# A change to a kernel

A Trainium2 kernel in Tile. Each change is traced through the code before it is run; then its result is given, and at the end why.

## The inputs

From the reference program:

~~~python
D_MODEL = 2048
BATCH = 1
SEQ = 256
DEPTH = 2
CHUNK = 64
RET_HEADS = 8
RET_HEAD_DIM = D_MODEL // 16
RET_WIDTH = RET_HEADS * RET_HEAD_DIM
LRU_WIDTH = D_MODEL // 2
LRU_GROUPS = 16
LRU_GROUP_DIM = LRU_WIDTH // LRU_GROUPS
CONV_W = 4
LRU_C = 8.0
MIX_WIDTH = RET_WIDTH + LRU_WIDTH
IN_WIDTH = 4 * RET_WIDTH + 2 * LRU_WIDTH
D_FF = ((8 * D_MODEL // 3 + 255) // 256) * 256
ROPE_BASE = 10000.0
EPS = 1e-6
kernel_name = "hybrid_retention_rglru_swiglu"
_drawn_inputs = setup_inputs
def setup_inputs(seed: int = 0) -> dict:
    key = jax.random.key(seed)
    ks = jax.random.split(key, 20)
    f32 = jnp.float32
    def nrm(k, shape, scale):
        return jax.random.normal(k, shape, f32) * scale
    def gain(k, shape):
        return 1.0 + 0.02 * jax.random.normal(k, shape, f32)
    u = jax.random.uniform(ks[13], (DEPTH, LRU_WIDTH), f32, 0.9, 0.999)
    a0 = u ** (1.0 / LRU_C)
    lam = jnp.log(a0) - jnp.log1p(-a0)
    return {
        "x": nrm(ks[0], (BATCH, SEQ, D_MODEL), 1.0),
        "norm1_g": gain(ks[1], (DEPTH, D_MODEL)),
        "w_in": nrm(ks[2], (DEPTH, D_MODEL, IN_WIDTH), D_MODEL ** -0.5),
        "ret_gn_g": gain(ks[3], (DEPTH, RET_WIDTH)),
        "lru_conv_w": nrm(ks[4], (DEPTH, CONV_W, LRU_WIDTH), CONV_W ** -0.5),
        "lru_conv_b": nrm(ks[5], (DEPTH, LRU_WIDTH), 0.01),
        "lru_wa": nrm(ks[6], (DEPTH, LRU_GROUPS, LRU_GROUP_DIM, LRU_GROUP_DIM), LRU_GROUP_DIM ** -0.5),
        "lru_ba": nrm(ks[7], (DEPTH, LRU_WIDTH), 0.01),
        "lru_wx": nrm(ks[8], (DEPTH, LRU_GROUPS, LRU_GROUP_DIM, LRU_GROUP_DIM), LRU_GROUP_DIM ** -0.5),
        "lru_bx": nrm(ks[9], (DEPTH, LRU_WIDTH), 0.01),
        "lru_lambda": lam,
        "lru_norm_g": gain(ks[10], (DEPTH, LRU_WIDTH)),
        "w_out": nrm(ks[11], (DEPTH, MIX_WIDTH, D_MODEL), MIX_WIDTH ** -0.5),
        "norm2_g": gain(ks[12], (DEPTH, D_MODEL)),
        "ffn_w_gate": nrm(ks[14], (DEPTH, D_MODEL, D_FF), D_MODEL ** -0.5),
        "ffn_w_up": nrm(ks[15], (DEPTH, D_MODEL, D_FF), D_MODEL ** -0.5),
        "ffn_w_down": nrm(ks[16], (DEPTH, D_FF, D_MODEL), D_FF ** -0.5),
        "final_g": gain(ks[17], (D_MODEL,)),
    }
def setup_inputs(seed=0):
    import zlib
    import numpy as np
    out = dict(_drawn_inputs(seed))
    spreads = {}
    factors = {'ret_gn_g': 5.821,
     'lru_ba': 21.531,
     'lru_bx': 8.0,
     'lru_norm_g': 3.199,
     'norm2_g': 3.268,
     'final_g': 7.986}
    for name, (base, spread) in spreads.items():
        noise = np.random.default_rng([zlib.crc32(name.encode()), seed]).standard_normal(out[name].shape)
        drawn = base * np.exp(spread * noise) if base else spread * noise
        out[name] = __import__('jax').numpy.asarray(drawn.astype(out[name].dtype))
    for name, factor in factors.items():
        out[name] = (out[name] * factor).astype(out[name].dtype)
    return out
~~~

## The kernel

This version passes the check below. Lines that stand in the diff are not repeated here, as marked.

~~~python
import math
from contextlib import ExitStack
import numpy as np
import concourse.bass as bass
import concourse.tile as tile
from concourse import mybir
from concourse._compat import with_exitstack
from concourse.masks import make_identity
F32 = mybir.dt.float32
F32R = mybir.dt.float32r
AF = mybir.ActivationFunctionType
ALU = mybir.AluOpType
P = 128
T = 256
D = 2048
DEPTH = 2
KD = D // P
NH = 8
DK = 128
NL = 8
DFF = 5632
# ... lines 22 to 28 stand in the diff
    ("g1", DEPTH * KD),
    ("g2", DEPTH * KD),
    ("gn", DEPTH * NH),
    ("cw", DEPTH * 4 * NL),
    ("cb", DEPTH * NL),
    ("ba", DEPTH * NL),
    ("bx", DEPTH * NL),
    ("lam", DEPTH * NL),
    ("ng", DEPTH * NL),
    ("gf", KD),
):
    PARAMS[_name] = (_at, _n)
    _at += _n
NPAR = _at
class Ticks:
    def __init__(self):
        self.now = 0
        self.waiting = {}
    def after(self, n, fn):
        self.waiting.setdefault(self.now + n, []).append(fn)
    def tick(self):
        self.now += 1
        for fn in self.waiting.pop(self.now, []):
            fn()
    def drain(self):
        while self.waiting:
            self.tick()
class Unit:
    def __init__(self, src, width, blocks, done=None, begin=None):
        self.src, self.width, self.blocks = src, width, blocks
        self.done, self.begin = done, begin
        self.split_at = (0, 2)
@with_exitstack
def trunk(ctx: ExitStack, tc, a, out):
    nc = tc.nc
    pool = lambda name, bufs, **k: ctx.enter_context(tc.tile_pool(name=name, bufs=bufs, **k))
    const = pool("const", 1)
    raw_p = pool("raw", 4)
    hi_p = pool("whi", 3)
    lo_p = pool("wlo", 3)
    op_p = pool("ops", 32)
    one_p = pool("one", 1)
    two_p = pool("two", 2)
# ... lines 72 to 88 stand in the diff
    units = []
    st = {}
    def pair(x_ap, scale=None):
        t = op_p.tile([P, 2, T], F32R, tag="op", name="op")
        if scale is None:
            S.activation(out=t[:, 0, :], in_=x_ap, func=AF.Copy)
            V.tensor_tensor(out=t[:, 1, :], in0=x_ap, in1=t[:, 0, :].bitcast(F32), op=ALU.subtract)
        else:
            S.activation(out=t[:, 0, :], in_=x_ap, func=AF.Copy, scale=scale)
            V.scalar_tensor_tensor(
                out=t[:, 1, :], in0=x_ap, scalar=scale, in1=t[:, 0, :].bitcast(F32),
# ... lines 100 to 111 stand in the diff
            st[key] = two_p.tile([P, T], F32, tag="acc", name="acc")
            S.activation(out=st[key], in_=x_ap, func=AF.Square)
        else:
# ... lines 115 to 124 stand in the diff
        def block(i):
            ks = order[i : i + 4]
            def run():
                if i == 0:
# ... lines 129 to 153 stand in the diff
            G.dma_start(out=c["d"], in_=a["decay"][h])
# ... lines 155 to 180 stand in the diff
            G.tensor_tensor(out=ve, in0=ve, in1=mhalf, op=ALU.pow)
            c["mv"], c["rs"] = mv, ve
            tk.after(2, normed)
        def normed():
            on = one_p.tile([P, 2, DK], F32, tag="on", name="on")
            for j in range(2):
                V.tensor_scalar(
                    out=on[:, j, :], in0=c["o"][:, j * DK : (j + 1) * DK],
                    scalar1=c["mv"][:, j, 0:1], scalar2=c["rs"][:, j : j + 1],
# ... lines 190 to 210 stand in the diff
        def x_begin():
            c["w"] = one_p.tile([P, 2, P], F32, tag="gw", name="gw")
            G.dma_start(out=c["w"], in_=a["gates"][l, n])
            c["x"] = tmp("xb", T + 3)
# ... lines 215 to 221 stand in the diff
            for j in range(3):
                V.scalar_tensor_tensor(
# ... lines 224 to 310 stand in the diff
                            hold["ps"] = [big_ps.tile([P, 512], F32, tag="big", name="v_ps") for _ in range(2)]
                        w = slice(kk * 512, (kk + 1) * 512)
                        x2 = st["h1", k]
                        for j in range(2):
                            t = slice(j * P, (j + 1) * P)
                            ps = hold["ps"][j]
                            PE.matmul(ps, lhsT=x2[:, 0, t], rhs=u.hi[:, w], start=k == 0, stop=False)
# ... lines 318 to 361 stand in the diff
                    rest()
                    first_done()
                u.blocks.insert(3, held)
                u.split_at = (4, 4)
            res.append(u)
        for t, (f0, nf) in enumerate(THIRDS):
# ... lines 368 to 380 stand in the diff
            for n in range(KD):
                def done(ps, n=n, t=t):
                    residual(n, ps)
                    if t == len(THIRDS) - 1:
# ... lines 385 to 478 stand in the diff
    ang = (np.arange(T, dtype=f)[:, None] * inv[None, :]).astype(f)
    cos, sin = np.cos(ang).T.astype(f), np.sin(ang).T.astype(f)
    rot = np.stack([np.concatenate([cos, cos]), np.concatenate([sin, -sin])], axis=1)
    log_g = np.log1p(-np.exp2(-5.0 - np.arange(NH)))
    n = np.arange(T)
    d = np.exp(log_g[:, None, None] * np.abs(n[:, None] - n[None, :]))
    d = d * (n[:, None] // CHUNK <= n[None, :] // CHUNK) * DK ** -0.5
    decay = np.concatenate([d[:, 0:128, :], d[:, 128:256, 128:256]], axis=2)
    return np.ascontiguousarray(rot, dtype=f), np.ascontiguousarray(decay, dtype=f)
def _columns(w, k0=0, nk=None):
    L, K, N = w.shape
    w = w.reshape(L, K // P, P, N // P, P)[:, k0 : (k0 + nk if nk else None)]
    w = w.transpose(0, 3, 2, 1, 4)
    return np.ascontiguousarray(w).reshape(L, N // P, P, -1)
def _lay_out(i):
    i = {k: np.asarray(v) for k, v in i.items()}
    a = {}
    a["x"] = np.ascontiguousarray(i["x"][0].reshape(T, KD, P).transpose(2, 1, 0))
    w = i["w_in"]
    R = NH * DK
    a["w_in"] = _columns(np.concatenate([w[:, :, : 2 * R], w[:, :, 3 * R :]], axis=2))
    v = w[:, :, 2 * R : 3 * R].reshape(DEPTH, 4, 4, P, 2, 512)
    a["w_v"] = np.ascontiguousarray(v.transpose(0, 4, 1, 3, 2, 5)).reshape(DEPTH, 2, 4, P, 2048)
    a["w_out"] = _columns(i["w_out"])
    a["w_gate"] = _columns(i["ffn_w_gate"])
    a["w_up"] = _columns(i["ffn_w_up"])
    for t, (f0, nf) in enumerate(THIRDS):
        a[f"w_down{t}"] = _columns(i["ffn_w_down"], f0, nf)
    g = np.zeros((DEPTH, NL, P, 2, P), np.float32)
    for j, name in enumerate(("lru_wa", "lru_wx")):
        for s in range(2):
            e = slice(64 * s, 64 * s + 64)
            g[:, :, e, j, e] = i[name][:, s::2]
    a["gates"] = g
    cols = {
        "g1": i["norm1_g"], "g2": i["norm2_g"], "gn": i["ret_gn_g"], "cw": i["lru_conv_w"],
        "cb": i["lru_conv_b"], "ba": i["lru_ba"], "bx": i["lru_bx"], "lam": i["lru_lambda"],
        "ng": i["lru_norm_g"], "gf": i["final_g"],
    }
    a["par"] = np.ascontiguousarray(np.concatenate([cols[k].reshape(-1, P) for k in PARAMS]).T)
    a["rot"], a["decay"] = _tables()
    return a
def kernel(**inputs):
    import concourse.bacc as bacc
    from concourse.bass_utils import run_bass_kernel_spmd
    nc = bacc.Bacc("TRN2", target_bir_lowering=False, num_devices=1)
    arrays = {f"in_{k}_dram": v for k, v in _lay_out(inputs).items()}
    aps = {
        k[3:-5]: nc.dram_tensor(k, v.shape, mybir.dt.from_np(v.dtype), kind="ExternalInput").ap()
        for k, v in arrays.items()
    }
    out = nc.dram_tensor("out_dram", (P, KD, T), F32, kind="ExternalOutput").ap()
    with tile.TileContext(nc) as tc:
        trunk(tc, aps, out)
    r = run_bass_kernel_spmd(nc, [arrays], core_ids=[0])
    got = np.asarray(r.results[0]["out_dram"])
    return np.ascontiguousarray(got.transpose(2, 1, 0)).reshape(1, T, D)
~~~

## The check

Each version is built for the chip and then run in the instruction-level simulator with its race detector on. The run must end, and the outputs must be finite and agree with the reference within bounds. A version can fail by a data race, a semaphore race, a deadlock, NaN or inf, wrong values, a read of memory that it has not written, or a refusal by the build. The simulator fills memory that was never written with NaN and refuses most reads of bytes that still belong to an earlier tile. Tile gives a tile its slot at its first write; tiles of one tag take their slots in the order in which the code first writes them, while other ready work may be reordered; a deadlock over slots is found when the kernel is built.

## Change 1, to the kernel above

~~~diff
--- before.py
+++ after.py
@@ -22,7 +22,8 @@
 NF = DFF // P
 CHUNK = 64
 EPS = 1e-6
-THIRDS = [(0, 16), (16, 16), (32, 12)]
+THIRDS = [(0, 16), (16, 14), (30, 14)]
+GELU = math.sqrt(2.0 / math.pi)
 PARAMS = {}
 _at = 0
 for _name, _n in (
@@ -72,17 +73,19 @@
     big_ps = pool("big", 4, space=bass.MemoryType.PSUM)
     sm_ps = pool("sm", 4, space=bass.MemoryType.PSUM)
     V, S, G, PE = nc.vector, nc.scalar, nc.gpsimd, nc.tensor
+    TWO = {"mix", "sg", "low", "z", "la", "lw", "lg"}
     def tmp(tag, n=T, dtype=F32):
-        pool = two_p if tag in ("mix", "sg") else one_p
-        return pool.tile([P, n], dtype, tag=tag, name=tag)
+        return (two_p if tag in TWO else one_p).tile([P, n], dtype, tag=tag, name=tag)
+    def small():
+        return sm_ps.tile([P, 512], F32, tag="sm", name="sm_ps")
     par = const.tile([P, NPAR], F32, name="par")
     rot = const.tile([P, 2, T], F32, name="rot")
     ones = const.tile([P, P], F32, name="ones")
     ident = const.tile([P, P], F32, name="ident")
-    eps = const.tile([P, 1], F32, name="eps")
     mhalf = const.tile([P, 2], F32, name="mhalf")
-    n8sp = const.tile([P, DEPTH * NL], F32, name="n8sp")
-    X = [const.tile([P, T], F32, name=f"x{k}") for k in range(KD)]
+    n4sp = const.tile([P, DEPTH * NL], F32, name="n4sp")
+    hb = const.tile([P, 2, DEPTH * NL], F32, name="hb")
+    X = const.tile([P, KD, T], F32, name="x")
     def col(name, i):
         return par[:, PARAMS[name][0] + i : PARAMS[name][0] + i + 1]
     tk = Ticks()
@@ -100,12 +103,27 @@
                 op0=ALU.mult, op1=ALU.subtract,
             )
         return t
-    def inv_rms(acc, n, key):
-        ps = sm_ps.tile([P, 512], F32, tag="sm", name="ssum")
-        PE.matmul(ps[:, :T], lhsT=ones, rhs=acc, start=True, stop=True)
+    def sums(parts, n, key):
+        ps = small()
+        for j in range(2):
+            for i, x in enumerate(parts):
+                PE.matmul(ps[:, j : j + 1], lhsT=x[:, j * P : (j + 1) * P], rhs=ones[:, 0:1],
+                          start=i == 0, stop=i == len(parts) - 1)
+        rc = two_p.tile([P, 2], F32, tag="rc", name="rc")
+        V.tensor_scalar(out=rc, in0=ps[:, 0:2], scalar1=1.0 / n, scalar2=EPS, op0=ALU.mult, op1=ALU.add)
+        G.tensor_tensor(out=rc, in0=rc, in1=mhalf, op=ALU.pow)
+        st[key + "c"] = rc
+    def spread(key):
+        dg = two_p.tile([P, 2, P], F32, tag="dg", name="dg")
+        ps = small()
+        for j in range(2):
+            V.tensor_scalar(out=dg[:, j, :], in0=ident, scalar1=st[key + "c"][:, j : j + 1], scalar2=None, op0=ALU.mult)
+        for j in range(2):
+            PE.matmul(ps[:, j * P : (j + 1) * P], lhsT=ones, rhs=dg[:, j, :], start=True, stop=True)
+        return ps[:, :T]
+    def rows(key):
         rs = two_p.tile([P, T], F32, tag="rs", name="rs")
-        S.activation(out=rs, in_=ps[:, :T], func=AF.Sqrt, scale=1.0 / n, bias=eps)
-        V.reciprocal(out=rs, in_=rs)
+        S.activation(out=rs, in_=spread(key), func=AF.Copy)
         st[key] = rs
     def accumulate(key, x_ap, first):
         if first:
@@ -115,10 +133,11 @@
             sq = tmp("sq")
             S.activation(out=sq, in_=x_ap, func=AF.Square)
             V.tensor_tensor(out=st[key], in0=st[key], in1=sq, op=ALU.add)
-    def mm3(ps, whi, wlo, x2, start, stop):
-        PE.matmul(ps, lhsT=whi, rhs=x2[:, 0, :], start=start, stop=False)
-        PE.matmul(ps, lhsT=whi, rhs=x2[:, 1, :], start=False, stop=False)
-        PE.matmul(ps, lhsT=wlo, rhs=x2[:, 0, :], start=False, stop=stop)
+    def joined_halves(ps):
+        low, z = tmp("low"), tmp("z")
+        S.activation(out=low, in_=ps[:, T : 2 * T], func=AF.Copy)
+        V.tensor_tensor(out=z, in0=ps[:, 0:T], in1=low, op=ALU.add)
+        return z
     def column_unit(src, n_k, operand, done, begin=None, order=None):
         u = Unit(src, n_k * P, [], begin=begin)
         order = order or list(range(n_k))
@@ -129,25 +148,32 @@
                     u.ps = big_ps.tile([P, 512], F32, tag="big", name="acc_ps")
                 for k in ks:
                     w = slice(k * P, (k + 1) * P)
-                    mm3(u.ps[:, :T], u.hi[:, w], u.lo[:, w], operand(k), k == order[0], k == order[-1])
+                    x2 = operand(k)
+                    PE.matmul(u.ps, lhsT=u.hi[:, w], rhs=x2.rearrange("p a t -> p (a t)"),
+                              start=k == order[0], stop=False)
+                    PE.matmul(u.ps[:, T : 2 * T], lhsT=u.lo[:, w], rhs=x2[:, 0, :],
+                              start=False, stop=k == order[-1])
             return run
         u.blocks += [block(i) for i in range(0, n_k, 4)]
-        u.done = (lambda: done(u.ps[:, :T])) if done else None
+        u.done = lambda: done(u.ps)
         return u
     def rotary(ps, name):
+        z = joined_halves(ps)
         t, u, o = tmp("rt"), tmp("ru"), tmp(name)
         c, s = st["rot"][:, 0, :], st["rot"][:, 1, :]
-        V.tensor_tensor(out=t, in0=ps, in1=c, op=ALU.mult)
-        V.tensor_tensor(out=u[0:64], in0=ps[64:128], in1=s[64:128], op=ALU.mult)
-        V.tensor_tensor(out=u[64:128], in0=ps[0:64], in1=s[0:64], op=ALU.mult)
+        V.tensor_tensor(out=t, in0=z, in1=c, op=ALU.mult)
+        V.tensor_tensor(out=u[0:64], in0=z[64:128], in1=s[64:128], op=ALU.mult)
+        V.tensor_tensor(out=u[64:128], in0=z[0:64], in1=s[0:64], op=ALU.mult)
         V.tensor_tensor(out=o, in0=t, in1=u, op=ALU.add)
         return o
     def head(l, h):
         c = {}
         def g_done(ps):
+            z = joined_halves(ps)
+            V.tensor_tensor(out=z, in0=z, in1=st["rs"], op=ALU.mult)
             c["g"] = tmp("sg")
-            V.tensor_tensor(out=c["g"], in0=ps, in1=st["rs"], op=ALU.mult)
-            S.activation(out=c["g"], in_=c["g"], func=AF.Silu)
+            S.activation(out=c["g"], in_=z, func=AF.Tanh, scale=0.5)
+            V.scalar_tensor_tensor(out=c["g"], in0=c["g"], scalar=1.0, in1=z, op0=ALU.add, op1=ALU.mult)
             tk.after(1, turned)
         def q_done(ps):
             c["d"] = tmp("dec", 384)
@@ -155,26 +181,31 @@
             c["q"] = rotary(ps, "qT")
         def k_done(ps):
             c["k"] = rotary(ps, "kT")
-            tk.after(1, scores)
+            tk.after(3, scores)
         def scores():
-            ps = sm_ps.tile([P, 512], F32, tag="sm", name="sc_ps")
+            ps = small()
             PE.matmul(ps[:, 0:256], lhsT=c["k"][:, 0:128], rhs=c["q"], start=True, stop=True)
             PE.matmul(ps[:, 256:384], lhsT=c["k"][:, 128:256], rhs=c["q"][:, 128:256], start=True, stop=True)
+            c["s_ps"] = ps
+            tk.after(1, decayed)
+        def decayed():
             c["s"] = tmp("sT", 384)
-            V.tensor_tensor(out=c["s"], in0=ps[:, :384], in1=c["d"], op=ALU.mult)
+            V.tensor_tensor(out=c["s"], in0=c["s_ps"][:, :384], in1=c["d"], op=ALU.mult)
             tk.after(2, weighted)
         def weighted():
             v = st["v"]
             e = slice(h * DK, (h + 1) * DK)
-            ps = sm_ps.tile([P, 512], F32, tag="sm", name="o_ps")
+            ps = small()
             PE.matmul(ps[:, 0:128], lhsT=c["s"][:, 0:128], rhs=v[:, 0, e], start=True, stop=True)
             PE.matmul(ps[:, 128:256], lhsT=c["s"][:, 128:256], rhs=v[:, 0, e], start=True, stop=False)
             PE.matmul(ps[:, 128:256], lhsT=c["s"][:, 256:384], rhs=v[:, 1, e], start=False, stop=True)
             c["o"] = ps
+            tk.after(1, moments)
+        def moments():
             bn = two_p.tile([P, 2, 6], F32, tag="bn", name="bn")
             mv = two_p.tile([P, 2, 2], F32, tag="mv", name="mv")
             for j in range(2):
-                V.bn_stats(out=bn[:, j, :], in_=ps[:, j * DK : (j + 1) * DK])
+                V.bn_stats(out=bn[:, j, :], in_=c["o"][:, j * DK : (j + 1) * DK])
                 V.bn_aggr(out=mv[:, j, :], in_=bn[:, j, :])
             ve = two_p.tile([P, 2], F32, tag="ve", name="ve")
             G.tensor_scalar(out=ve, in0=mv[:, :, 1], scalar1=EPS, scalar2=None, op0=ALU.add)
@@ -190,21 +221,24 @@
                     op0=ALU.subtract, op1=ALU.mult,
                 )
             c["on"] = on
-            tk.after(1, turned)
+            tk.after(2, turned)
         def turned():
             if "g" not in c or "on" not in c or "turned" in c:
                 return
             c["turned"] = True
-            ps = sm_ps.tile([P, 512], F32, tag="sm", name="t_ps")
+            ps = small()
             for j in range(2):
                 PE.transpose(ps[:, j * P : (j + 1) * P], c["on"][:, j, :], ident)
+            c["t_ps"] = ps
+            tk.after(1, gated)
+        def gated():
             m = tmp("mix")
             V.scalar_tensor_tensor(
-                out=m, in0=ps[:, :T], scalar=col("gn", l * NH + h), in1=c["g"],
+                out=m, in0=c["t_ps"][:, :T], scalar=col("gn", l * NH + h), in1=c["g"],
                 op0=ALU.mult, op1=ALU.mult,
             )
-            st["mix", l, h] = pair(m)
-        return g_done, q_done, k_done
+            st["mix", l, h] = pair(m, 0.5)
+        return q_done, k_done, g_done
     def lru(l, n):
         c = {}
         i = l * NL + n
@@ -215,7 +249,8 @@
             G.memset(c["x"][:, 0:3], 0.0)
         def x_done(ps):
             x = c["x"]
-            V.tensor_tensor(out=x[:, 3 : T + 3], in0=ps, in1=st["rs"], op=ALU.mult)
+            z = joined_halves(ps)
+            V.tensor_tensor(out=x[:, 3 : T + 3], in0=z, in1=st["rs"], op=ALU.mult)
             xc = tmp("xc")
             w = lambda j: col("cw", (l * 4 + j) * NL + n)
             S.activation(out=xc, in_=x[:, 3 : T + 3], func=AF.Identity, scale=w(3), bias=col("cb", i))
@@ -224,87 +259,92 @@
                     out=xc, in0=x[:, j : j + T], scalar=w(j), in1=xc, op0=ALU.mult, op1=ALU.add
                 )
             c["xc"] = xc
-            tk.after(2, gates)
+            tk.after(4, gates)
         def gates():
-            ps = sm_ps.tile([P, 512], F32, tag="sm", name="g_ps")
+            ps = small()
             for j in range(2):
                 PE.matmul(ps[:, j * T : (j + 1) * T], lhsT=c["w"][:, j, :], rhs=c["xc"], start=True, stop=True)
-            r, g, at, sq = tmp("lr"), tmp("li"), tmp("la"), tmp("lq")
-            S.activation(out=r, in_=ps[:, 0:T], func=AF.Sigmoid, bias=col("ba", i))
-            S.activation(out=g, in_=ps[:, T : 2 * T], func=AF.Sigmoid, bias=col("bx", i))
-            S.activation(out=at, in_=r, func=AF.Exp, scale=n8sp[:, i : i + 1])
-            S.activation(out=r, in_=r, func=AF.Tanh, scale=n8sp[:, i : i + 1])
-            S.activation(out=sq, in_=at, func=AF.Square)
-            c.update(r=r, g=g, a=at, sq=sq)
+            c["g_ps"] = ps
+            tk.after(1, decays)
+        def decays():
+            r, g, at, tl, w = tmp("lr"), tmp("lg"), tmp("la"), tmp("lt"), tmp("lw")
+            n4 = n4sp[:, i : i + 1]
+            S.activation(out=r, in_=c["g_ps"][:, 0:T], func=AF.Tanh, scale=0.5, bias=hb[:, 0, i : i + 1])
+            S.activation(out=g, in_=c["g_ps"][:, T : 2 * T], func=AF.Tanh, scale=0.5, bias=hb[:, 1, i : i + 1])
+            S.activation(out=at, in_=r, func=AF.Exp, scale=n4, bias=n4)
+            S.activation(out=tl, in_=r, func=AF.Tanh, scale=n4, bias=n4)
+            S.activation(out=w, in_=at, func=AF.Square)
+            c.update(t=tl, g=g, a=at, w=w)
             tk.after(2, inputs)
         def inputs():
-            V.scalar_tensor_tensor(out=c["sq"], in0=c["sq"], scalar=1.0, in1=c["r"], op0=ALU.add, op1=ALU.mult)
-            S.activation(out=c["sq"], in_=c["sq"], func=AF.Sqrt, scale=-1.0)
-            V.tensor_tensor(out=c["g"], in0=c["g"], in1=c["xc"], op=ALU.mult)
-            tk.after(1, scan)
+            V.scalar_tensor_tensor(out=c["w"], in0=c["w"], scalar=1.0, in1=c["t"], op0=ALU.add, op1=ALU.mult)
+            V.scalar_tensor_tensor(out=c["g"], in0=c["g"], scalar=1.0, in1=c["xc"], op0=ALU.add, op1=ALU.mult)
+            st.setdefault(("lru", l, n // 2), []).append((c["w"], scan))
+            if n % 2:
+                tk.after(1, roots)
+        def roots():
+            for w, then in st["lru", l, n // 2]:
+                S.activation(out=w, in_=w, func=AF.Sqrt, scale=-0.25)
+            for w, then in st["lru", l, n // 2]:
+                tk.after(1, then)
         def scan():
-            V.tensor_tensor(out=c["g"], in0=c["g"], in1=c["sq"], op=ALU.mult)
-            V.tensor_tensor_scan(out=c["r"], data0=c["a"], data1=c["g"], initial=0.0, op0=ALU.mult, op1=ALU.add)
-            c["h"] = c["r"]
-            joined()
+            V.tensor_tensor(out=c["g"], in0=c["g"], in1=c["w"], op=ALU.mult)
+            h = tmp("lh")
+            V.tensor_tensor_scan(out=h, data0=c["a"], data1=c["g"], initial=0.0, op0=ALU.mult, op1=ALU.add)
+            y = st["y", l, n]
+            V.scalar_tensor_tensor(out=y, in0=h, scalar=0.5, in1=y, op0=ALU.mult, op1=ALU.mult)
+            accumulate(("ya", l), y, n == 0)
+            if n == NL - 1:
+                tk.after(2, lambda: sums([st["ya", l]], NL * P, "yr"))
+                tk.after(4, lambda: rows("yr"))
+                for k in range(NL):
+                    tk.after(6 + k, lambda k=k: scaled(k))
         def y_done(ps):
+            z = joined_halves(ps)
             y = one_p.tile([P, T], F32, tag=f"y{n}", name="y")
-            V.tensor_tensor(out=y, in0=ps, in1=st["rs"], op=ALU.mult)
-            S.activation(out=y, in_=y, func=AF.Gelu_apprx_tanh)
-            c["y"] = y
-            tk.after(1, joined)
-        def joined():
-            if "h" not in c or "y" not in c or "joined" in c:
-                return
-            c["joined"] = True
-            y = c["y"]
-            V.tensor_tensor(out=y, in0=c["h"], in1=y, op=ALU.mult)
-            accumulate(("ya", l), y, n == 0)
             st["y", l, n] = y
-            if n == NL - 1:
-                tk.after(2, lambda: inv_rms(st["ya", l], NL * P, ("yr", l)))
-                for k in range(NL):
-                    tk.after(4 + k, lambda k=k: scaled(k))
+            V.tensor_tensor(out=y, in0=z, in1=st["rs"], op=ALU.mult)
+            c["y2"] = tmp("y2")
+            S.activation(out=c["y2"], in_=y, func=AF.Square)
+            tk.after(1, cubic)
+        def cubic():
+            y2 = c["y2"]
+            V.tensor_scalar(out=y2, in0=y2, scalar1=0.044715, scalar2=1.0, op0=ALU.mult, op1=ALU.add)
+            V.tensor_tensor(out=y2, in0=y2, in1=st["y", l, n], op=ALU.mult)
+            S.activation(out=y2, in_=y2, func=AF.Tanh, scale=GELU)
+            tk.after(1, gelu)
+        def gelu():
+            y = st["y", l, n]
+            V.scalar_tensor_tensor(out=y, in0=c["y2"], scalar=1.0, in1=y, op0=ALU.add, op1=ALU.mult)
         def scaled(k):
             m = tmp("mix")
             V.scalar_tensor_tensor(
-                out=m, in0=st["y", l, k], scalar=col("ng", l * NL + k), in1=st["yr", l],
+                out=m, in0=st["y", l, k], scalar=col("ng", l * NL + k), in1=st["yr"],
                 op0=ALU.mult, op1=ALU.mult,
             )
             st["mix", l, NH + k] = pair(m)
         return x_begin, x_done, y_done
+    def residual(k, ps):
+        V.tensor_tensor(out=X[:, k, :], in0=ps[:, T : 2 * T], in1=X[:, k, :], op=ALU.add)
+        V.tensor_tensor(out=X[:, k, :], in0=ps[:, 0:T], in1=X[:, k, :], op=ALU.add)
     def after_residual(k, nxt, gains):
-        if nxt is not None:
-            st[nxt, k] = pair(X[k], gains(k))
-            accumulate("xa", X[k], k == 0)
-            if k == KD - 1:
-                tk.after(2, lambda: inv_rms(st["xa"], D, "rs"))
-        else:
-            accumulate("xa", X[k], k == 0)
-            S.activation(out=X[k], in_=X[k], func=AF.Copy, scale=gains(k))
-    def residual(k, ps):
-        V.tensor_tensor(out=X[k], in0=ps, in1=X[k], op=ALU.add)
-    def layer_head(l):
-        def rotation():
-            r = one_p.tile([P, 2, T], F32, tag="rotl", name="rotl")
-            for j in range(2):
-                V.tensor_tensor(out=r[:, j, :], in0=rot[:, j, :], in1=st["rs"], op=ALU.mult)
-            st["rot"] = r
-            ps = sm_ps.tile([P, 512], F32, tag="sm", name="rc_ps")
-            for j in range(2):
-                PE.matmul(ps[:, j : j + 1], lhsT=st["rs"][0:1, j * P : (j + 1) * P], rhs=ones[0:1, 0:1], start=True, stop=True)
-            rc = two_p.tile([P, 2], F32, tag="rc", name="rc")
-            V.tensor_copy(out=rc, in_=ps[:, 0:2])
-            st["rc"] = rc
-            st["v"] = one_p.tile([P, 2, NH * DK], F32, tag="v", name="v")
-        return rotation
+        accumulate("xa", X[:, k, :], k == 0)
+        st[nxt, k] = pair(X[:, k, :], gains(k))
+        if k == KD - 1:
+            tk.after(2, lambda: sums([st["xa"]], D, "rs"))
+            tk.after(4, lambda: rows("rs"))
+    def rotation():
+        r = one_p.tile([P, 2, T], F32, tag="rotl", name="rotl")
+        for j in range(2):
+            V.tensor_tensor(out=r[:, j, :], in0=rot[:, j, :], in1=st["rs"], op=ALU.mult)
+        st["rot"] = r
     def v_units(l):
         res = []
         for g in range(2):
             hold = {}
             for s in range(4):
                 u = Unit(a["w_v"][l, g, s], 2048, [])
-                def block(kk, u=u, s=s, hold=hold, g=g):
+                def block(kk, u=u, s=s, hold=hold):
                     def run():
                         k = s * 4 + kk
                         if k == 0:
@@ -318,44 +358,43 @@
                             PE.matmul(ps, lhsT=x2[:, 0, t], rhs=u.lo[:, w], start=False, stop=False)
                             PE.matmul(ps, lhsT=x2[:, 1, t], rhs=u.hi[:, w], start=False, stop=k == KD - 1)
                     return run
+                def evacuate(hold=hold, g=g):
+                    if g == 0:
+                        st["v"] = one_p.tile([P, 2, NH * DK], F32, tag="v", name="v")
+                    for j in range(2):
+                        S.activation(
+                            out=st["v"][:, j, g * 512 : (g + 1) * 512], in_=hold["ps"][j],
+                            func=AF.Copy, scale=st["rsc"][:, j : j + 1],
+                        )
                 u.blocks = [block(kk) for kk in range(4)]
                 if s == 3:
-                    def done(hold=hold, g=g):
-                        for j in range(2):
-                            S.activation(
-                                out=st["v"][:, j, g * 512 : (g + 1) * 512], in_=hold["ps"][j],
-                                func=AF.Copy, scale=st["rc"][:, j : j + 1],
-                            )
-                    u.done = done
+                    u.done = lambda f=evacuate, g=g: tk.after(8, f) if g == 0 else f()
                 res.append(u)
         return res
+    REC_AFTER = [2, 3, 2, 3, 2, 3, 2]
     def layer_units(l):
         res = v_units(l)
-        rotation = layer_head(l)
-        res[0].begin = lambda: tk.after(5, rotation)
+        res[0].begin = lambda: tk.after(22, rotation)
         proj = lambda n, done, begin=None: column_unit(
             a["w_in"][l, n], KD, lambda k: st["h1", k], done, begin)
-        heads, rec = [], []
+        heads = []
         for h in range(NH):
-            g_done, q_done, k_done = head(l, h)
+            q_done, k_done, g_done = head(l, h)
             heads += [proj(h, q_done), proj(8 + h, k_done), proj(16 + h, g_done)]
+        heads[-4], heads[-3], heads[-2] = heads[-3], heads[-2], heads[-4]
         for n in range(NL):
             x_begin, x_done, y_done = lru(l, n)
-            rec.append([proj(24 + n, x_done, x_begin), proj(32 + n, y_done)])
-        for n in range(NL):
-            res += rec[n] + [heads.pop(0)]
-        res += heads
-        order = list(range(8, 16)) + list(range(8))
+            res += [proj(24 + n, x_done, x_begin), proj(32 + n, y_done)]
+            for _ in range(REC_AFTER[n] if n < NL - 1 else len(heads)):
+                res.append(heads.pop(0))
+        order = [0, 1, 2, 3, 4, 5, 6] + list(range(8, 16)) + [7]
         for n in range(KD):
             def done(ps, n=n):
                 residual(n, ps)
                 after_residual(n, "h2", lambda k: col("g2", l * KD + k))
-            u = column_unit(
-                a["w_out"][l, n], KD, lambda k: st["mix", l, k], done,
-                order=order,
-            )
+            u = column_unit(a["w_out"][l, n], KD, lambda k: st["mix", l, k], done, order=order)
             if n == 0:
-                first, rest, first_done = u, u.blocks.pop(), u.done
+                rest, first_done = u.blocks.pop(), u.done
                 u.done = None
             if n == 1:
                 def held(rest=rest, first_done=first_done):
@@ -368,13 +407,15 @@
             for f in range(f0, f0 + nf):
                 c = {}
                 def gate(ps, c=c):
+                    z = joined_halves(ps)
                     c["g"] = tmp("sg")
-                    V.tensor_tensor(out=c["g"], in0=ps, in1=st["rs"], op=ALU.mult)
-                    S.activation(out=c["g"], in_=c["g"], func=AF.Silu)
+                    V.tensor_tensor(out=z, in0=z, in1=st["rs"], op=ALU.mult)
+                    S.activation(out=c["g"], in_=z, func=AF.Silu)
                 def up(ps, c=c, f=f):
+                    z = joined_halves(ps)
                     m = tmp("mix")
-                    V.tensor_tensor(out=m, in0=ps, in1=st["rs"], op=ALU.mult)
-                    V.tensor_tensor(out=m, in0=m, in1=c["g"], op=ALU.mult)
+                    V.tensor_tensor(out=c["g"], in0=c["g"], in1=st["rs"], op=ALU.mult)
+                    V.tensor_tensor(out=m, in0=z, in1=c["g"], op=ALU.mult)
                     st["act", f] = pair(m)
                 res.append(column_unit(a["w_gate"][l, f], KD, lambda k: st["h2", k], gate))
                 res.append(column_unit(a["w_up"][l, f], KD, lambda k: st["h2", k], up))
@@ -385,94 +426,115 @@
                         if l + 1 < DEPTH:
                             after_residual(n, "h1", lambda k: col("g1", (l + 1) * KD + k))
                         else:
-                            after_residual(n, None, lambda k: col("gf", k))
+                            last(n)
                 res.append(column_unit(a[f"w_down{t}"][l, n], nf, lambda k, f0=f0: st["act", f0 + k], done))
         return res
+    def last(k):
+        if k < KD - 1:
+            accumulate("xa", X[:, k, :], k == 0)
+        else:
+            st["sq"] = tmp("sq")
+            V.tensor_tensor(out=st["sq"], in0=X[:, k, :], in1=X[:, k, :], op=ALU.mult)
+        S.activation(out=X[:, k, :], in_=X[:, k, :], func=AF.Copy, scale=col("gf", k))
     for l in range(DEPTH):
         units += layer_units(l)
-    AHEAD, SPLIT = 4, 2
-    def load(n):
+    AHEAD = 4
+    def load(n, parts=1):
         if n < len(units):
             u = units[n]
-            u.raw = raw_p.tile([P, 2048], F32, tag="raw", name="raw")
+            if not hasattr(u, "raw"):
+                u.raw = raw_p.tile([P, 2048], F32, tag="raw", name="raw")
             nc.sync.dma_start(out=u.raw[:, : u.width], in_=u.src)
-    def split(n, part):
+    def split(n, part, parts=2):
         if n >= len(units):
             return
         u = units[n]
         if part == 0:
             u.hi = hi_p.tile([P, 2048], F32R, tag="whi", name="whi")
             u.lo = lo_p.tile([P, 2048], F32R, tag="wlo", name="wlo")
-        w = slice(part * u.width // 2, (part + 1) * u.width // 2)
+        w = slice(part * u.width // parts, (part + 1) * u.width // parts)
         S.activation(out=u.hi[:, w], in_=u.raw[:, w], func=AF.Copy)
         V.tensor_tensor(out=u.lo[:, w], in0=u.raw[:, w], in1=u.hi[:, w].bitcast(F32), op=ALU.subtract)
+    i0, nl = PARAMS["lam"]
+    sp = [const.tile([P, nl], F32, name=f"sp{j}") for j in range(4)]
+    def softplus():
+        lam = par[:, i0 : i0 + nl]
+        V.tensor_scalar(out=sp[0], in0=lam, scalar1=-1.0, scalar2=None, op0=ALU.mult)
+        V.tensor_tensor(out=sp[1], in0=sp[0], in1=lam, op=ALU.max)
+        S.activation(out=sp[1], in_=sp[1], func=AF.Exp, scale=-1.0)
+        V.tensor_scalar(out=sp[2], in0=sp[1], scalar1=2.0, scalar2=None, op0=ALU.add)
+        V.reciprocal(out=sp[2], in_=sp[2])
+        V.tensor_tensor(out=sp[1], in0=sp[1], in1=sp[2], op=ALU.mult)
+        V.tensor_tensor(out=sp[2], in0=sp[1], in1=sp[1], op=ALU.mult)
+        V.memset(sp[3], 1.0 / 17.0)
+        for j in range(15, 0, -2):
+            V.tensor_tensor(out=sp[3], in0=sp[3], in1=sp[2], op=ALU.mult)
+            V.tensor_scalar(out=sp[3], in0=sp[3], scalar1=1.0 / j, scalar2=None, op0=ALU.add)
+        V.tensor_tensor(out=sp[3], in0=sp[3], in1=sp[1], op=ALU.mult)
+        V.tensor_scalar(out=sp[0], in0=sp[0], scalar1=0.0, scalar2=None, op0=ALU.max)
+        V.scalar_tensor_tensor(out=sp[3], in0=sp[3], scalar=2.0, in1=sp[0], op0=ALU.mult, op1=ALU.add)
+        V.tensor_scalar(out=n4sp, in0=sp[3], scalar1=-4.0, scalar2=None, op0=ALU.mult)
+        for j, name in enumerate(("ba", "bx")):
+            b0 = PARAMS[name][0]
+            V.tensor_scalar(out=hb[:, j, :], in0=par[:, b0 : b0 + nl], scalar1=0.5, scalar2=None, op0=ALU.mult)
     with tc.manual_schedule():
-        G.dma_start(out=par, in_=a["par"])
-        nc.sync.dma_start(out=X[0], in_=a["x"][:, 0])
-        load(0)
-        for k in range(1, KD):
-            S.dma_start(out=X[k], in_=a["x"][:, k])
-        G.dma_start(out=rot, in_=a["rot"])
+        S.dma_start(out=par, in_=a["par"])
+        first = units[0]
+        first.raw = raw_p.tile([P, 2048], F32, tag="raw", name="raw")
+        for q in range(4):
+            nc.sync.dma_start(out=X[:, q, :], in_=a["x"][:, q])
+            w = slice(q * 512, (q + 1) * 512)
+            nc.sync.dma_start(out=first.raw[:, w], in_=first.src[:, w])
         for n in range(1, AHEAD):
+            nc.sync.dma_start(out=X[:, 4 * n : 4 * n + 4, :], in_=a["x"][:, 4 * n : 4 * n + 4])
             load(n)
+        S.dma_start(out=rot, in_=a["rot"])
         V.memset(ones, 1.0)
-        V.memset(eps, EPS)
         V.memset(mhalf, -0.5)
         make_identity(nc, ident)
-        i0, n = PARAMS["lam"]
-        lam = par[:, i0 : i0 + n]
-        sp = [const.tile([P, n], F32, name=f"sp{j}") for j in range(4)]
-        def softplus():
-            V.tensor_scalar(out=sp[0], in0=lam, scalar1=-1.0, scalar2=None, op0=ALU.mult)
-            V.tensor_tensor(out=sp[1], in0=sp[0], in1=lam, op=ALU.max)
-            S.activation(out=sp[1], in_=sp[1], func=AF.Exp, scale=-1.0)
-            V.tensor_scalar(out=sp[2], in0=sp[1], scalar1=2.0, scalar2=None, op0=ALU.add)
-            V.reciprocal(out=sp[2], in_=sp[2])
-            V.tensor_tensor(out=sp[1], in0=sp[1], in1=sp[2], op=ALU.mult)
-            V.tensor_tensor(out=sp[2], in0=sp[1], in1=sp[1], op=ALU.mult)
-            V.memset(sp[3], 1.0 / 17.0)
-            for j in range(15, 0, -2):
-                V.tensor_tensor(out=sp[3], in0=sp[3], in1=sp[2], op=ALU.mult)
-                V.tensor_scalar(out=sp[3], in0=sp[3], scalar1=1.0 / j, scalar2=None, op0=ALU.add)
-            V.tensor_tensor(out=sp[3], in0=sp[3], in1=sp[1], op=ALU.mult)
-            V.tensor_scalar(out=sp[0], in0=sp[0], scalar1=0.0, scalar2=None, op0=ALU.max)
-            V.scalar_tensor_tensor(out=sp[3], in0=sp[3], scalar=2.0, in1=sp[0], op0=ALU.mult, op1=ALU.add)
-            V.tensor_scalar(out=n8sp, in0=sp[3], scalar1=-8.0, scalar2=None, op0=ALU.mult)
-        split(0, 0)
-        for k in range(KD):
-            st["h1", k] = pair(X[k], col("g1", k))
-            if k == 3:
-                split(0, 1)
-            if k == 9:
-                split(1, 0)
-        split(1, 1)
+        def operands(n, q):
+            split(n, q, 4)
+            k = 4 * n + q
+            st["h1", k] = pair(X[:, k, :], col("g1", k))
+        for q in range(4):
+            operands(0, q)
         xa = two_p.tile([P, T], F32, tag="acc", name="acc")
-        G.tensor_tensor(out=xa, in0=X[0], in1=X[0], op=ALU.mult)
+        G.tensor_tensor(out=xa, in0=X[:, 0, :], in1=X[:, 0, :], op=ALU.mult)
         for k in range(1, KD):
             sq = tmp("sq")
-            G.tensor_tensor(out=sq, in0=X[k], in1=X[k], op=ALU.mult)
+            G.tensor_tensor(out=sq, in0=X[:, k, :], in1=X[:, k, :], op=ALU.mult)
             G.tensor_tensor(out=xa, in0=xa, in1=sq, op=ALU.add)
-        tk.after(12, lambda: inv_rms(xa, D, "rs"))
-        tk.after(13, layer_head(0))
-        tk.after(14, softplus)
-        units[0].begin = None
+        tk.after(19, lambda: sums([xa], D, "rs"))
+        tk.after(21, lambda: rows("rs"))
+        tk.after(27, softplus)
         for n, u in enumerate(units):
             load(n + AHEAD)
             if u.begin:
                 u.begin()
             for b, block in enumerate(u.blocks):
-                for part in range(2):
-                    if b == u.split_at[part]:
-                        split(n + SPLIT, part)
+                if n < 3:
+                    operands(n + 1, b)
+                else:
+                    for part in range(2):
+                        if b == u.split_at[part]:
+                            split(n + 2, part)
+                            if n == 3:
+                                split(4, part)
                 block()
                 tk.tick()
             if u.done:
                 u.done()
         tk.drain()
-        inv_rms(st["xa"], D, "rs")
+        sums([st["xa"], st["sq"]], D, "rs")
+        ps = spread("rs")
+        rs = two_p.tile([P, T], F32, tag="rs", name="rs")
+        S.activation(out=rs, in_=ps, func=AF.Copy)
         for k in range(KD):
-            (G if k % 4 == 3 else V).tensor_tensor(out=X[k], in0=X[k], in1=st["rs"], op=ALU.mult)
-            (nc.sync if k % 2 == 0 else S).dma_start(out=out[:, k], in_=X[k])
+            if k % 4 == 3:
+                G.tensor_tensor(out=X[:, k, :], in0=X[:, k, :], in1=rs, op=ALU.mult)
+            else:
+                V.tensor_tensor(out=X[:, k, :], in0=X[:, k, :], in1=ps, op=ALU.mult)
+            (nc.sync if k % 2 == 0 else S).dma_start(out=out[:, k], in_=X[:, k, :])
 def _tables():
     f = np.float32
     inv = (f(1.0) / (f(10000.0) ** (np.arange(0, DK, 2, dtype=f) / f(DK)))).astype(f)
~~~

### Trace

1. The hunks, in order.
- `THIRDS` becomes 16/14/14 and `GELU` is added.
- `X` becomes one tile and `eps` is gone.
- `inv_rms` is replaced by `sums`, `spread` and `rows` (tags `rc`, `dg`, `rs`).
- `mm3` is replaced by two matmuls over a full `big` bank, plus `joined_halves` (tags `low`, `z`).
- `rotary` reads `z`. In `head`, Silu goes through Tanh, with new delays and stages.
- `lru`: sigmoids go through Tanh, `roots` is shared by pairs, GELU is written out, `c["w"]` is reused.
- `residual` adds both halves. `rotation` and, for g=0, `evacuate` are delayed, and `evacuate` uses `st["rsc"]`.
- Unit order, `order`, FFN algebra, `last`, `load`, `split(parts)`, the prologue and the final norm change.

2. Tick clock. Each unit of 16 k has 4 blocks, so unit n ends at tick 4(n+1) and its `done` runs there. Units 0–7 are V. After them come x0=8, y0=9, q0=10, k0=11, x1=12, y1=13, g0=14, q1=15, k1=16, x2=17, y2=18, g1=19, q2=20, x3=21, y3=22. `REC_AFTER` sums to 17, and x7=39, y7=40 are followed by 7 head units, 41–47.

3. Are `rsc`, `rs` and `rot` written before they are read?
- Layer 0: `sums` runs at 19, `rows` at 21 and `rotation` at 0+22. `evacuate` for g=0 runs at 16+8=24 and reads `st["rsc"]`, set at 19. `softplus` at 27 precedes the first `decays` at 41.
- Layer 1, with start tick B: `sums` B+2, `rows` B+4, `rotation` B+22.
- `hold["ps"]` for g=0 holds 2 `big` banks until 24 and g=1 holds 2 from 16 to 32. That is 4 of 4, and unit 8 allocates after `evacuate` at 32.

4. PSUM groups.
- `column_unit`: the first matmul has `start=True` and writes all 512 columns, one bank. Every later matmul, including those on `[T:2T]`, finds its bits set and adds. Columns 0–255 give hi·hi and columns 256–511 give hi·lo + lo·hi, the same three terms as `mm3`.
- `sums` with two parts: column 0 finishes both parts before column 1's `start`. The Trainium skill, "PSUM — Partial Sum Buffer", says that `first_mm` clears bits and not data, so column 0 survives.
- `joined_halves` and `residual` take one PSUM input each. In the final loop `G` reads `rs` in SBUF and only `V` reads `ps`.
- In `rotary`, `z[64:128]` pairs with `s[64:128]`, so both inputs start on the same partition.

5. Splits. `operands(n+1, b)` covers units 1–3 and h1 for k = 4–15. At n=3, `split(5, 0)` is traced before `split(4, 0)`. Live `whi` tiles are units 3, 5 and 4, which is 3 slots. Units 5 and 4 take the slots of units 1 and 2, whose matmuls are already traced. `load(4)` is traced at n=0, so both raw tiles exist by then. At n=4, `split(6)` needs unit 3's slot, which is finished.

6. Algebra.
- (tanh(z/2)+1)·z = 2·silu, and `pair(m, 0.5)` undoes the factor.
- log a = n4·(r+1) = −8·sp·σ.
- (a²+1)·tanh(log a) = a²−1, so Sqrt with scale −0.25 gives ½√(1−a²), and the doubled `g` cancels the ½.
- The doubled GELU is met by `scalar=0.5` in `scan`.
- The reuse of `c["w"]` is safe: `gates` reads the gate weights one tick before `decays` overwrites the key.

7. LRU pair 0/1 by tick.
- x0 is done at 36 (`xc`), then `gates` 40, `decays` 41, `inputs` 43.
- x1 is done at 52, then `gates` 56, `decays` 57, `inputs` 59, `roots` 60, and both `scan` at 61.
- Tags `la`, `lg` and `lw` hold n=0 and n=1 until 61, which needs 2 slots and `TWO` gives 2. n=2 allocates at 77.
- `xc`, `lr` and `lt` (1 slot each) are last read by 43, before they are rewritten at 52 and 57.
- y1 is done at 56 and `gelu` runs at 58, before 61. For n=7: x7 is done at 160, `scan` 169, `sums` 171, `rows` 173, `scaled` 175–182.

8. Heads.
- Head 0: k0 done 48, `scores` 51, `decayed` 52, `weighted` 54, `moments` 55, `normed` 57, `turned` 59 returns early, g0 done 60, `turned` 61, `gated` 62. `dec` is next written at q1, tick 64.
- Heads indices 17–23 are, after the swap, g5, q6, k6, q7, k7, g6, g7 at units 41–47. They are done at 168, 172, 176, 180, 184, 188 and 192.

9. Does the swap break a one-slot tag? Head 6: `scores` 179, then `decayed` at tick 180. `tk.tick()` of unit 44's last block runs before `u.done()`, so `decayed` reads `dec` before q7 takes that tag at 180. `qT` was read at 179. Then `weighted` 182, `normed` 185 writes `on`, g6 is done at 188 and `turned` at 189 reads `on`. Head 7: `scores` 187, `decayed` 188, `weighted` 190, `moments` 191, `normed` 193. `on` is rewritten at 193, after its read at 189. `sg` holds g6 from 188 to 190 and g7 from 192, inside 2 slots. Head 7 continues with `turned` 195 and `gated` 196.

10. Is `mix` 7 ready? Unit 48 runs blocks from 192 to 195 over k 0–3, then 4, 5, 6, 8, then 9–12. Head 6 was gated at 190. The popped block (13, 14, 15, 7) is inserted at index 3 of unit 49 and runs at tick 198, after 196. Unit 49's own last block follows it. With `split_at = (4, 4)` the split of unit 51 waits until unit 48's `whi` has been read.

11. Tag `rs` (2 slots). `rs` from tick 21 is read up to g7 at 192 and `yr` lives from 173 to 182. The norm2 `rs` is allocated after both are released. In the FFN, gate 0 is done 4 ticks after the last residual, and `rows` fires in that same tick before `done`.

12. Tag `op` (32 slots). h1 (16) lives to 192, with mix 0–6 and 8–15 adding 15, so the total is 31. Mix 7 arrives after h1 is freed. Mix 16 plus h2 16 is 32, and so is h2 16 plus act 16. In the last third, act 14 plus the next h1 16 is 30, since h2 is dead by then.

13. SBUF per partition, in bytes.
- raw, whi, wlo: 81920. op: 65536.
- const: X 16384, rot 2048, ones and ident 1024, par 896, small tiles about 500, for 20850.
- two: 10 tags of 2×1024 (mix, sg, low, z, la, lw, lg, acc, rs, dg) give 20480, and the small tags about 300.
- one: v 8192, y 8192, rotl 2048, dec and sT 3072, xb 1056, and 13 tiles of 1024 (sq, rt, ru, qT, kT, on, gw, xc, lr, lt, lh, y2 make 12, so 12288), for 34848.
- The total is about 223,900 B, or 218.7 KiB.
- The Trainium skill, "SBUF — State Buffer", gives 224 KiB active and about 208 KiB (212,992 B) usable after the descriptor scratch, which the `G.dma_start` calls use.
- The earlier version lacks low, z, la×2, lw, lg and dg (12288) plus lt, lh and y2 (3072). It had li, lq, la (3072), so it totals about 211,600 B, just under 212,992. That agrees with its passing and with 208 KiB as the limit.
- The new total exceeds the limit by about 11 KB.

14. Weighing. Ordering, slot counts and algebra all close in steps 2–12. The space sum in step 13 does not close, and it is met at allocation, before anything runs. The forecast is a refusal by the build for lack of SBUF.

Verdict before the run: the build refuses it (chance of passing: 22 in 100).

### Result

The version was refused by the build.

~~~text
ValueError: Not enough space for pool "two" with 20.3125 kb per partition, max_allocated=0 in MemoryType.SB. There was 10.40625 kb per partition left
  Pool allocated at kernel.py:65
  line 594, in kernel: trunk(tc, aps, out)
~~~

## Trying a fix

Step 13 found this. Its list for pool "two", ten 2 KiB tags plus about 300 B, is the message's 20.3125 kb; the other pools leave 10.40625 kb. The shortage is 9.90625 kb, near the step's 11 KB. A repair must free that much without breaking slot lifetimes.

~~~diff
--- before.py
+++ after.py
@@ -65,5 +65,5 @@
     pool = lambda name, bufs, **k: ctx.enter_context(tc.tile_pool(name=name, bufs=bufs, **k))
     const = pool("const", 1)
-    raw_p = pool("raw", 4)
+    raw_p = pool("raw", 3)
     hi_p = pool("whi", 3)
     lo_p = pool("wlo", 3)
@@ -74,5 +74,5 @@
     sm_ps = pool("sm", 4, space=bass.MemoryType.PSUM)
     V, S, G, PE = nc.vector, nc.scalar, nc.gpsimd, nc.tensor
-    TWO = {"mix", "sg", "low", "z", "la", "lw", "lg"}
+    TWO = {"mix", "sg", "la", "lw", "lg"}
     def tmp(tag, n=T, dtype=F32):
         return (two_p if tag in TWO else one_p).tile([P, n], dtype, tag=tag, name=tag)
@@ -115,5 +115,5 @@
         st[key + "c"] = rc
     def spread(key):
-        dg = two_p.tile([P, 2, P], F32, tag="dg", name="dg")
+        dg = one_p.tile([P, 2, P], F32, tag="dg", name="dg")
         ps = small()
         for j in range(2):
@@ -488,5 +488,6 @@
         for n in range(1, AHEAD):
             nc.sync.dma_start(out=X[:, 4 * n : 4 * n + 4, :], in_=a["x"][:, 4 * n : 4 * n + 4])
-            load(n)
+            if n < AHEAD - 1:
+                load(n)
         S.dma_start(out=rot, in_=a["rot"])
         V.memset(ones, 1.0)
@@ -509,5 +510,8 @@
         tk.after(27, softplus)
         for n, u in enumerate(units):
-            load(n + AHEAD)
+            if n <= AHEAD:
+                load(n + AHEAD - 1)
+            if n >= AHEAD:
+                load(n + AHEAD)
             if u.begin:
                 u.begin()
~~~

Three `raw` slots free 8 KiB; single `low`, `z` and `dg` free 3 KiB. Pool "two" needs 14.3125 kb against 15.40625 kb left. The last readers of `low`, `z` and `dg` precede the next write. Unit 0 starts with raw 1, 2 and 3; unit 4, after both splits in unit 3, holds 6, 7 and 8. Later units also need three. The new risks are this startup shift and a second fault that the refusal hid. Chance of passing: 84 in 100.

The patched version deadlocked.

~~~text
DeadlockException: Deadlock detected!
Tile y2_1231 (needed by I-1232, InstActivation from kernel.py::308) is waiting for a slot of tag 'y2' (without tag= or offset=, a tile's tag is its name) of pool 'one' (bufs=1); all of that tag's slots are held by y_1229.
Tile raw_1301 (needed by I-1302, InstDMACopy from kernel.py::447) is waiting for a slot of tag 'raw' (without tag= or offset=, a tile's tag is its name) of pool 'raw' (bufs=3); all of that tag's slots are held by raw_1108, raw_1168, raw_1233.
If the tiles on a line above must be live at the same time, raise bufs= for their tag or give some of them another tag.
  line 597, in kernel: with tile.TileContext(nc) as tc:
~~~

### A second try, on top of the first

The first fault, the space refusal, is gone; a second one that it hid shows. `y_done` gives `y` the tag `f"y{n}"`, which at n=2 is "y2", and the change's line `c["y2"] = tmp("y2")` uses the same tag in pool 'one', bufs=1. So y_1229 holds the slot that y2_1231 needs. That `y` is released only after `gelu`, `scan` and `scaled`, which come later, and `gelu` itself needs the blocked square. The raw line follows: the splits come after I-1232 on `S`. With 18 the unit of y at n=2, raw_1108, raw_1168 and raw_1233 are units 21, 22 and 23, and raw_1301, unit 24, awaits the split of 21. The scratch tile needs its own tag; the other `tmp` tags do not match y0 to y7.

~~~diff
--- before.py
+++ after.py
@@ -305,5 +305,5 @@
             st["y", l, n] = y
             V.tensor_tensor(out=y, in0=z, in1=st["rs"], op=ALU.mult)
-            c["y2"] = tmp("y2")
+            c["y2"] = tmp("yq")
             S.activation(out=c["y2"], in_=y, func=AF.Square)
             tk.after(1, cubic)
~~~

The tag "yq" is used nowhere else, and each such tile is last read by `gelu` two ticks after `y_done`, at least 16 ticks before the next. The slots of `raw` then drain as the splits run. The new tag costs 1 KiB, because "y2" was one slot for both: 14.40625 kb remain for a pool "two" of 14.3125 kb. That fits by 96 B. The main risk is a further hidden fault in slots or values. Chance of passing: 85 in 100.

The patched version passed the check.

The run confirms that the pools fit with 96 B spare and that the "yq" tag ends the deadlock. The patch cures both faults for the check; it was not run on a chip. It gives up the fourth slot of `raw`, the double slots of `low`, `z` and `dg`, and the earlier loads of units 3 to 7. No run tested those space edits singly. "at least 16 ticks before the next" holds from `y_done`; from `gelu` it is 14.

## Why change 1 failed

Every SBUF pool here stays open to the end and reserves its tags times its `bufs` for the whole kernel, so the sum must stay under the space left after the descriptor scratch. The Trainium skill, "SBUF — State Buffer", gives that as about 208 KiB. The earlier kernel stayed under it with 11,360 B less.

Tag strings in one pool, however formed, share slots: tiles live together need distinct tags or enough `bufs`. Earlier, no `tmp("y2")` existed.

On a chip. The build refuses this version, so no program exists and nothing reaches a chip.

The trace in hindsight. Step 13 decided the refusal, by the right cause; its list for "two" and its figure for the earlier total hold.

False in step 13:
- "par 896": `NPAR` is 240 columns, 960 B, so const is 20,896.
- "y2 make 12 … 34848": tag "y2" is already among the eight `f"y{n}"` tags, so 11 tiles and 33,824.
- "about 223,900 B": 222,976.
- "plus lt, lh and y2 (3072)": the earlier version already had tag "y2", so 2,048. The earlier total still comes out right, because this 1,024 cancels the 1,024 counted too many in the new total.
- "about 11 KB": 10,144 B.

False in step 14: "slot counts … all close". The deadlock after the first try shows the clash on tag "y2" at n=2; the patched version, with "yq", passes.

False in step 9: "`turned` 195 and `gated` 196" for head 7. `g_done` at 192 queues `turned` for tick 193 behind `normed`, which `moments` queued at 191, so `turned` acts at 193 and `gated` at 194. Step 10 repeats 196; its conclusion stands, since the popped block runs at 198.

To carry over. When a change adds tags or moves tags into a multi-slot pool in a kernel already near the usable SBUF limit, add all pools in bytes, one entry per distinct tag string. Expand formatted tags such as `f"y{n}"` while doing so, since they can coincide with a new literal tag in the same pool.
